# A change to a kernel

A Trainium2 kernel in Tile for eight cores. Each change is traced through the code before it is run; then its result is given, and at the end why.

## The inputs

From the reference program:

~~~python
D_MODEL = 2048
BATCH = 1
SEQ = 512
DEPTH = 1
GRID_W = 64
ROPE_THETA = 10000.0
Q_BLOCK = 128
EPS = 1e-6
HEAD_DIM = 128
HA = 8
HKV = 2
G_A = HA // HKV
HB = 8
QK_NOPE = 128
QK_ROPE = 64
V_DIM = 128
KV_RANK = 512
QK_B = QK_NOPE + QK_ROPE
W_QA = HA * HEAD_DIM
W_KA = HKV * HEAD_DIM
W_VA = HKV * HEAD_DIM
W_QB = HB * QK_B
W_CKV = KV_RANK
W_KPE = QK_ROPE
W_IN = W_QA + W_KA + W_VA + W_QB + W_CKV + W_KPE
MIX_A = HA * HEAD_DIM
MIX_B = HB * V_DIM
MIX_W = MIX_A + MIX_B
D_FF = 4 * D_MODEL
N_MOD = 6
kernel_name = "hybrid_gqa_mla_axialrope_block"
_drawn_inputs = setup_float32
def setup_float32(seed: int = 0) -> dict:
    key = jax.random.key(0)
    ks = jax.random.split(key, 20)
    f = jnp.float32
    def w(k, shape, fan_in):
        return jax.random.normal(k, shape, f) * (fan_in ** -0.5)
    def gain(k, shape):
        return 1.0 + 0.05 * jax.random.normal(k, shape, f)
    L = DEPTH
    return {
        "x": jax.random.normal(ks[0], (BATCH, SEQ, D_MODEL), f),
        "c": jax.random.normal(ks[1], (BATCH, D_MODEL), f),
        "w_ada": w(ks[2], (L, D_MODEL, N_MOD * D_MODEL), D_MODEL),
        "b_ada": 0.02 * jax.random.normal(ks[3], (L, N_MOD * D_MODEL), f),
        "g_pre_attn": gain(ks[4], (L, D_MODEL)),
        "w_in": w(ks[5], (L, D_MODEL, W_IN), D_MODEL),
        "g_q_a": gain(ks[6], (L, HEAD_DIM)),
        "g_k_a": gain(ks[7], (L, HEAD_DIM)),
        "g_ckv": gain(ks[8], (L, KV_RANK)),
        "w_kv_b": w(ks[9], (L, KV_RANK, HB * (QK_NOPE + V_DIM)), KV_RANK),
        "g_out_a": gain(ks[10], (L, MIX_A)),
        "g_out_b": gain(ks[11], (L, MIX_B)),
        "w_out": w(ks[12], (L, MIX_W, D_MODEL), MIX_W),
        "g_post_attn": gain(ks[13], (L, D_MODEL)),
        "g_pre_mlp": gain(ks[14], (L, D_MODEL)),
        "w_mlp_in": w(ks[15], (L, D_MODEL, D_FF), D_MODEL),
        "w_mlp_out": w(ks[16], (L, D_FF, D_MODEL), D_FF),
        "g_post_mlp": gain(ks[17], (L, D_MODEL)),
    }
def setup_float32(seed=0):
    import zlib
    import numpy as np
    out = dict(_drawn_inputs(seed))
    spreads = {}
    factors = {'g_pre_attn': 7.518,
     'g_q_a': 8.0,
     'g_k_a': 8.0,
     'g_ckv': 3.505,
     'g_out_a': 3.224,
     'g_out_b': 3.352}
    for name, (base, spread) in spreads.items():
        noise = np.random.default_rng([zlib.crc32(name.encode()), seed]).standard_normal(out[name].shape)
        drawn = base * np.exp(spread * noise) if base else spread * noise
        out[name] = __import__('jax').numpy.asarray(drawn.astype(out[name].dtype))
    for name, factor in factors.items():
        out[name] = (out[name] * factor).astype(out[name].dtype)
    return out
def setup_inputs():
    return {k: jnp.asarray(v).astype(jnp.bfloat16) for k, v in setup_float32(0).items()}
~~~

## The kernel

This version passes the check below.

~~~python
import numpy as np
import ml_dtypes
import concourse.bass as bass
from concourse import mybir
BF = mybir.dt.bfloat16
F32 = mybir.dt.float32
ALU = mybir.AluOpType
ACT = mybir.ActivationFunctionType
AX = mybir.AxisListType
RG = [list(range(8))]
ALL = ("core_a", "core_b", "hbm")
EPS = 1e-6
def input_shard_spec():
    return {
        "w_kv_b": (None, None, ALL),
        "w_mlp_in": (None, None, ALL),
        "w_mlp_out": (None, ALL, None),
    }
def _rope_np(dim):
    t = np.arange(512)
    row, col = (t // 64).astype(np.float32), (t % 64).astype(np.float32)
    half = dim // 2
    inv = np.float32(10000.0) ** (-np.arange(0, half, 2, dtype=np.float32) / np.float32(half))
    ar, ac = row[:, None] * inv, col[:, None] * inv
    ang = np.concatenate([ar, ar, ac, ac], axis=-1).astype(np.float32)
    def lay(a):
        d = a.shape[1] // 2
        a = a.reshape(4, 16, 8, 2 * d).transpose(0, 2, 1, 3).reshape(4, 128, 2 * d)
        return np.concatenate([a[:, :, 0:d // 2].transpose(1, 0, 2).reshape(128, -1), a[0, :, d:d + d // 2]], 1)
    return lay(np.cos(ang)).astype(np.float32), lay(np.sin(ang)).astype(np.float32)
def kernel(tc, ins, outs):
    nc = tc.nc
    V, S, G, T = nc.vector, nc.scalar, nc.gpsimd, nc.tensor
    out = outs[0]
    def gate(later, *earlier, sync=True):
        kind = mybir.DependencyClass.Sync if sync else mybir.DependencyClass.NoSync
        for e in earlier:
            tc.add_manual_dep(later.ins, e.ins.name, mybir.DependencyInfo(kind, mybir.DependencyReason.DATA), reason="pace")
    p = np.arange(128)
    ident = np.eye(128, dtype=np.float32)
    selY = np.zeros((128, 2, 32), np.float32)
    for t in range(2):
        for i in range(16):
            selY[np.arange(8) * 16 + i, t, t * 16 + i] = 1
    selX = np.zeros((8, 128, 2, 32), np.float32)
    for k in range(8):
        for t in range(2):
            for i in range(16):
                selX[k, 16 * k + i, t, 16 * t + i] = 1
    cb = np.concatenate([ident, selY.reshape(128, -1)], 1).astype(ml_dtypes.bfloat16)
    hh = ((p[:, None] % 16 == p[None, :] % 16) & (p[:, None] // 64 == p[None, :] // 64)).astype(np.float32)
    cosA, sinA = _rope_np(128)
    cosB, sinB = _rope_np(64)
    cf = np.concatenate([np.full((128, 1), 1 / 16, np.float32), hh], 1).astype(np.float32)
    ctab = np.concatenate([cosA, sinA, cosB, sinB], 1).astype(np.float32)
    d_cb = nc.inline_tensor(cb, name="c_bf")
    d_cf = nc.inline_tensor(cf, name="c_f32")
    d_tab = nc.inline_tensor(ctab, name="c_tab")
    d_sx = nc.inline_tensor(selX.reshape(1024, 64).astype(ml_dtypes.bfloat16), name="c_selx")
    pid = nc.sync.partition_id()
    pidg = nc.gpsimd.partition_id()
    import contextlib
    es = contextlib.ExitStack()
    with es:
        sb = es.enter_context(tc.sbuf_pool(name="sb", bufs=1))
        ovp = es.enter_context(tc.sbuf_pool(name="ov", bufs=1))
        psp = es.enter_context(tc.psum_pool(name="ps", bufs=1))
        K = 1024
        def ov(shape, dt, name, kb):
            return ovp.tile(shape, dt, name=name, tag=name, offset=int(kb * K))
        def st(shape, dt=BF, name=None, tag=None, bufs=1):
            return sb.tile(shape, dt, name=name, tag=tag or name, bufs=bufs)
        def ps(name, shape, dt=F32, tag="acc"):
            return psp.tile(shape, dt, name=name, tag=tag, bufs={"acc": 4, "tp": 2, "sm": 2}[tag])
        def xchg(pairs, stream, **kw):
            with tc.collective(replica_groups=RG, shared_outs=[o[:] for o, _ in pairs], sems=len(pairs), stream=stream) as cc:
                incs = [cc.remote_dma_broadcast_einops(o[:], i, remote_sem=s, **kw) for (o, i), s in zip(pairs, cc.sems)]
                trig = list(cc.triggers)
                for (o, _), s, n in zip(pairs, cc.sems, incs):
                    cc.wait_inc(s, n, acquire=[o[:]])
            return trig
        nc.scalar.preload_act_table_set("natural_log_exp_and_others")
        ET = mybir.EngineType
        es.enter_context(tc.manual_schedule(engines={ET.PE, ET.Activation, ET.DVE, ET.Pool}))
        DS = nc.sync.dma_start
        ct = st([128, 16], BF, "ct")
        DS(out=ct[:], in_=ins["c"][0, :].rearrange("(p j) -> p j", j=16))
        consb = st([128, 192], BF, "consb")
        DS(out=consb[:], in_=d_cb[:, :])
        x = ov([128, 4, 2048], BF, "x", 0)
        xin = ins["x"][0].rearrange("(t i s) d -> t s i d", i=16, s=8)
        DS(out=x[:, 0, :], in_=xin[0])
        consf = st([128, 129], F32, "consf")
        wa = ins["w_ada"][0].rearrange("(p j) n -> p j n", j=16)
        ada1 = [ov([128, 4, 512], BF, f"ada1_{k}", 64 + 4 * k) for k in range(4)]
        bsl = st([128, 6], BF, "bsl")
        ba = ins["b_ada"][0]
        for k in range(4):
            DS(out=ada1[k][:, :, 0:256], in_=wa[:, 4 * k:4 * k + 4, bass.ds(pid * 256, 256)])
            DS(out=ada1[k][:, :, 256:512], in_=wa[:, 4 * k:4 * k + 4, bass.ds(pid * 256 + 2048, 256)])
            if k == 0:
                DS(out=consf[:, 0:1], in_=d_cf[:, 0:1])
                DS(out=bsl[:, 0:2], in_=ba[bass.ds(pid * 256, 256)].rearrange("(j p) -> p j", p=128))
                DS(out=bsl[:, 2:4], in_=ba[bass.ds(pid * 256 + 2048, 256)].rearrange("(j p) -> p j", p=128))
                DS(out=bsl[:, 4:6], in_=ins["g_pre_attn"][0, bass.ds(pid * 256, 256)].rearrange("(j p) -> p j", p=128))
        for t in range(1, 4):
            DS(out=x[:, t, :], in_=xin[t])
        eps = st([128, 1], F32, "eps")
        V.memset(eps[:], EPS)
        ones = st([128, 128], BF, "ones")
        V.memset(ones[:], 1.0)
        identb = consb[:, 0:128]
        selYb = consb[:, 128:192].rearrange("p (t m) -> p t m", t=2)
        hhf = consf[:, 1:129]
        s16 = consf[:, 0:1]
        def rstd(o, ss, n, w):
            tmp = st([128, w], F32, "rstdtmp%d" % w, bufs=2)
            S.activation(tmp[:], ss, ACT.Ln, bias=eps[:, 0:1], scale=1.0 / n)
            S.activation(o, tmp[:], ACT.Exp, scale=-0.5)
        ca = st([128, 16], F32, "ca")
        ce = st([128, 16], F32, "ce")
        V.tensor_scalar(ce[:], ct[:], -1.0, 80.0, ALU.mult, ALU.min)
        S.activation(ce[:], ce[:], ACT.Exp)
        V.tensor_scalar(ce[:], ce[:], 1.0, None, ALU.add)
        V.reciprocal(ce[:], ce[:])
        V.tensor_tensor(ca[:], ce[:], ct[:], ALU.mult)
        chi = st([128, 16], BF, "chi")
        clo = st([128, 16], BF, "clo")
        V.tensor_copy(chi[:], ca[:])
        V.tensor_tensor(clo[:], ca[:], chi[:], ALU.subtract)
        chl = st([128, 16, 2], BF, "chl")
        V.tensor_copy(chl[:, :, 0], chi[:])
        V.tensor_copy(chl[:, :, 1], clo[:])
        crep = st([128, 16, 32], BF, "crep")
        V.tensor_copy(crep[:, :, 0:16], chi[:].unsqueeze(2).broadcast_to([128, 16, 16]))
        V.tensor_copy(crep[:, :, 16:32], clo[:].unsqueeze(2).broadcast_to([128, 16, 16]))
        def matvec(tiles, name):
            acc = ps("mv_" + name, [128, 512], tag="sm")
            for k in range(4):
                for q in range(4):
                    T.matmul(acc[32 * q:32 * q + 32, :], lhsT=crep[:, 4 * k + q, :], rhs=tiles[k][:, q, :],
                             start=(k == 0), stop=(k == 3))
            rows = ov([128, 512], F32, "mvrows" + name, {"b0": 147, "b1": 155.25}[name])
            V.tensor_copy(rows[:], acc[:])
            return rows
        n_ev = [0]
        def evac(o, i, scale=None, e=None):
            n_ev[0] += 1
            if e == "S" or (e is None and n_ev[0] % 2):
                if scale is None:
                    return S.copy(o, i)
                return S.activation(o, i, ACT.Copy, scale=scale)
            if scale is None:
                return V.tensor_copy(o, i)
            return V.tensor_scalar(o, i, scale, None, ALU.mult)
        xT = ov([128, 16, 512], BF, "xT", 16)
        ssx = st([128, 4], F32, "ssx")
        rx = st([128, 4], F32, "rx")
        junkx = ov([128, 2048], BF, "junkx", 32)
        junk = st([128, 512], BF, "junk")
        def xsq(t):
            S.activation(junkx[:], x[:, t, :], ACT.Square, accum_out=ssx[:, t:t + 1])
        def xtr(t, gs, e):
            for g in gs:
                tp = ps("xtp", [128, 4, 128], BF, tag="acc")
                for c in range(4):
                    T.transpose(tp[:, c, :], x[:, t, (4 * g + c) * 128:(4 * g + c + 1) * 128], identb)
                evac(xT[:, 4 * g:4 * g + 4, 128 * t:128 * t + 128], tp[:], e=e[g % len(e)])
        xsq(0)
        xtr(0, range(4), "V")
        mps = ps("mps", [128, 4, 2], tag="sm")
        for k in range(4):
            for q in range(4):
                for b in range(4):
                    mpsw = T.matmul(mps[:, b, :], lhsT=ada1[k][:, q, 128 * b:128 * b + 128], rhs=chl[:, 4 * k + q, :],
                                    start=(k + q + b == 0), stop=(k + q + b == 9))
        modp = st([128, 4], F32, "modp")
        V.tensor_tensor(modp[:], mps[:, :, 0], bsl[:, 0:4], ALU.add)
        V.tensor_tensor(modp[:], modp[:], mps[:, :, 1], ALU.add)
        modw = V.scalar_tensor_tensor(modp[:, 2:4], modp[:, 2:4], 1.0, bsl[:, 4:6], ALU.add, ALU.mult)
        modall = st([128, 8, 4], F32, "modall")
        xchg([(modall, modp[:])], None, repeat="R p f -> S p R f")
        for t in range(1, 4):
            xtr(t, range(4), "V")
            xsq(t)
        shbf = st([128, 16], BF, "shbf")
        V.tensor_copy(shbf[:].rearrange("p (r j) -> p r j", j=2), modall[:, :, 0:2])
        shrep = [shbf[:, c:c + 1].broadcast_to([128, 128]) for c in range(16)]
        W = ov([128, 16, 520], BF, "W", 96)
        wi = ins["w_in"][0].rearrange("(c p) n -> p c n", p=128)
        for k in range(2):
            cs = slice(8 * k, 8 * k + 8)
            for d in (DS(out=W[:, cs, 0:64], in_=wi[:, cs, bass.ds(pid * 64 + 1024, 64)]),
                      DS(out=W[:, cs, 64:128], in_=wi[:, cs, bass.ds(pid * 64 + 3072, 64)]),
                      DS(out=W[:, cs, 128:136], in_=wi[:, cs, bass.ds(pid * 8 + 3584, 8)])):
                gate(d, mpsw)
        gqk = st([128, 2, 128], BF, "gqk")
        DS(out=gqk[:, 0, :], in_=ins["g_q_a"][0, :].partition_broadcast(128))
        DS(out=gqk[:, 1, :], in_=ins["g_k_a"][0, :].partition_broadcast(128))
        selX_ = st([128, 2, 32], BF, "selX")
        DS(out=selX_[:].rearrange("p a b -> p (a b)"), in_=d_sx[bass.ds(pid * 128, 128), :])
        tab = ov([128, 480], F32, "tab", 112.5)
        DS(out=tab[:], in_=d_tab[:, :])
        DS(out=W[:, :, 136:264], in_=wi[:, :, bass.ds(pid * 128, 128)])
        DS(out=W[:, :, 264:520], in_=wi[:, :, bass.ds(pid * 192 + 1536, 256)])
        gcol = st([128, 2], BF, "gcol")
        DS(out=gcol[:, 0:1], in_=ins["g_out_a"][0, bass.ds(pid * 128, 128)].unsqueeze(1))
        DS(out=gcol[:, 1:2], in_=ins["g_out_b"][0, bass.ds(pid * 128, 128)].unsqueeze(1))
        gckv = st([128, 4], BF, "gckv")
        DS(out=gckv[:], in_=ins["g_ckv"][0].rearrange("(j p) -> p j", p=128))
        gcolf = st([128, 2], F32, "gcolf")
        gckvf = st([128, 4], F32, "gckvf")
        for c in range(16):
            evac(xT[:, c, :], xT[:, c, :], modall[:, c // 2, 2 + c % 2:3 + c % 2], e="V")
        rstd(rx[:], ssx[:], 2048, 4)
        gtab = [ov([128, 4, 128], F32, f"gtab{k}", 118.5 + 2 * k) for k in range(4)]
        def expand(E, o, k, d, g):
            f = d // 4
            k0 = k * 160 if d == 128 else 320 + k * 80
            row = tab[:, k0:k0 + 4 * f].rearrange("p (t f) -> p t f", f=f)
            col = tab[:, k0 + 4 * f:k0 + 5 * f].unsqueeze(1).broadcast_to([128, 4, f])
            for h, src in enumerate((row, col)):
                for w in range(2):
                    e = 2 * h + w
                    dst = o[:, :, f * e:f * e + f]
                    if g is None:
                        last = E.tensor_copy(dst, src)
                    else:
                        last = E.tensor_tensor(dst, src, g[:, f * e:f * e + f].unsqueeze(1).broadcast_to([128, 4, f]), ALU.mult)
            return last
        tB = [st([128, 4, 64], F32, f"tB{k}") for k in range(2)]
        t_cB, t_sB = tB[0][:], tB[1][:]
        psS = [ps(f"psS{t}", [128, 136]) for t in range(4)]
        bps = ps("bps", [128, 136], tag="sm")
        for c in range(16):
            T.matmul(bps[:], lhsT=shrep[c], rhs=W[:, c, 0:136], start=(c == 0), stop=(c == 15))
            for t in range(4):
                T.matmul(psS[t][:], lhsT=xT[:, c, 128 * t:128 * t + 128], rhs=W[:, c, 0:136], start=(c == 0), stop=(c == 15))
        bias = st([128, 456], F32, "bias")
        S.copy(bias[:, 0:136], bps[:])
        kvs = st([128, 4, 136], BF, "kvs")
        for t in range(4):
            kvw = V.scalar_tensor_tensor(kvs[:, t, :], psS[t][:], rx[:, t:t + 1], bias[:, 0:136], ALU.mult, ALU.add)
        kvg = ov([128, 8, 4, 136], BF, "kvg", 134.5)
        for m in range(2):
            expand(G, tB[m], m, 64, None)
        gtw = []
        for k in range(2):
            for m in range(2):
                gtw.append(expand(V, gtab[2 * k + m], m, 128, gqk[:, k, :]))
        kvtrig = xchg([(kvg, kvs[:])], None, repeat="R p t f -> S p R t f")
        def proj(c0, c1, nm, tag):
            bp = ps("b" + nm, [128, c1 - c0], tag="sm")
            for c in range(16):
                T.matmul(bp[:], lhsT=shrep[c], rhs=W[:, c, c0:c1], start=(c == 0), stop=(c == 15))
            S.copy(bias[:, c0:c1], bp[:])
            def run(t):
                acc = ps("p" + nm, [128, c1 - c0], tag=tag)
                for c in range(16):
                    T.matmul(acc[:], lhsT=xT[:, c, 128 * t:128 * t + 128], rhs=W[:, c, c0:c1], start=(c == 0), stop=(c == 15))
                return acc
            return run
        big = []
        def bulk(first=None, lag=3, **kw):
            d = DS(**kw)
            if first is not None:
                gate(d, first)
            if len(big) >= lag:
                gate(d, big[-lag])
            big.append(d)
            return d
        wkv = st([128, 4, 256], BF, "wkv")
        bulk(first=gtw[1], out=wkv[:], in_=ins["w_kv_b"][0].rearrange("(c p) n -> p c n", p=128))
        wo = ov([128, 2, 2048], BF, "wo", 126.5)
        for h in range(2):
            bulk(first=gtw[1], out=wo[:, h, :], in_=ins["w_out"][0, bass.ds(pid * 128 + 1024 * h, 128), :])
        bcol = st([128, 4, 2], BF, "bcol")
        gcol3 = st([128, 3, 2], BF, "gcol3")
        for k in range(2):
            DS(out=bcol[:, :, k], in_=ba.rearrange("(m d) -> m d", m=6)[2:6, bass.ds(pid * 256 + 128 * k, 128)].rearrange("m p -> p m"))
        for k, nm in enumerate(("g_post_attn", "g_pre_mlp", "g_post_mlp")):
            DS(out=gcol3[:, k, :], in_=ins[nm][0, bass.ds(pid * 256, 256)].rearrange("(j p) -> p j", p=128))
        DS(out=consf[:, 1:129], in_=d_cf[:, 1:129])
        ada2 = []
        for gcp in range(2):
            tiles = [ov([128, 4, 512], BF, f"ada2_{gcp}_{k}", 64 + 16 * gcp + 4 * k) for k in range(4)]
            for k in range(4):
                for mm in range(2):
                    off = 2048 * (2 + 2 * gcp + mm)
                    bulk(out=tiles[k][:, :, 256 * mm:256 * mm + 256], in_=wa[:, 4 * k:4 * k + 4, bass.ds(pid * 256 + off, 256)])
            ada2.append(tiles)
        W1 = [ov([128, 16, 256], BF, f"W1_{k}", 32 + 8 * k) for k in range(4)]
        w1in = ins["w_mlp_in"][0].rearrange("(c p) n -> p c n", p=128)
        def w1load(zw):
            for c in range(16):
                bulk(first={1: zw[0], 2: zw[0], 3: zw[4], 4: zw[5], 5: zw[5], 6: zw[5], 12: hsw[0], 13: hsw[0], 14: hsw[0]}.get(c), out=W1[c // 4][:, 4 * (c % 4):4 * (c % 4) + 4, :], in_=w1in[:, 4 * (c % 4):4 * (c % 4) + 4, 256 * (c // 4):256 * (c // 4) + 256])
        def rope(o, src, ctab_, stab_, D, E, ts, rs=None):
            n = len(ts)
            sl = slice(ts[0], ts[-1] + 1)
            a = st([128, 4, D], F32, "ropeA%d" % D, bufs=1)
            b = st([128, 4, D], F32, "ropeB%d" % D, bufs=1)
            if rs is None:
                E.tensor_tensor(a[:, 0:n], src[:, sl], ctab_[:, sl], ALU.mult)
                E.tensor_tensor(b[:, 0:n], src[:, sl], stab_[:, sl], ALU.mult)
            else:
                for t in ts:
                    E.scalar_tensor_tensor(a[:, t, :], src[:, t, :], rs[:, t:t + 1], ctab_[:, t, :], ALU.mult, ALU.mult)
                    E.scalar_tensor_tensor(b[:, t, :], src[:, t, :], rs[:, t:t + 1], stab_[:, t, :], ALU.mult, ALU.mult)
            f = D // 4
            av = a[:, 0:n].rearrange("p t (h w f) -> p (t h) w f", w=2, f=f)
            bv = b[:, 0:n].rearrange("p t (h w f) -> p (t h) w f", w=2, f=f)
            oview = o[:, sl].rearrange("p t (h w f) -> p (t h) w f", w=2, f=f)
            E.tensor_tensor(oview[:, :, 0, :], av[:, :, 0, :], bv[:, :, 1, :], ALU.subtract)
            E.tensor_tensor(oview[:, :, 1, :], av[:, :, 1, :], bv[:, :, 0, :], ALU.add)
        def tpose4(dst, src, D, e, ts=(0, 1, 2, 3)):
            tp = ps("tp4", [128, 512], BF, tag="tp")
            a, b = 128 * ts[0], 128 * ts[-1] + 128
            for t in ts:
                T.transpose(tp[0:D, 128 * t:128 * t + 128], src(t), identb)
            evac(dst[:, a:b], tp[0:D, a:b], e=e)
        qaf = ov([128, 4, 128], F32, "qaf", 144)
        qproja = proj(136, 264, "qa", "acc")
        ssq = st([128, 4], F32, "ssq")
        rq = st([128, 4], F32, "rq")
        scA = st([128, 4], F32, "scA")
        nscA = st([128, 4], F32, "nscA")
        qar = st([128, 4, 128], BF, "qar")
        def qap(t):
            acc = qproja(t)
            V.scalar_tensor_tensor(qaf[:, t, :], acc[:], rx[:, t:t + 1], bias[:, 136:264], ALU.mult, ALU.add)
            S.activation(junk[:, 0:128], qaf[:, t, :], ACT.Square, accum_out=ssq[:, t:t + 1])
        def qan(ts):
            sl = slice(ts[0], ts[-1] + 1)
            rstd(rq[:, sl], ssq[:, sl], 128, 2)
            S.activation(scA[:, sl], rq[:, sl], ACT.Copy, scale=128 ** -0.5)
            S.activation(nscA[:, sl], rq[:, sl], ACT.Copy, scale=-(128 ** -0.5))
            rope(qar, qaf, gtab[0], gtab[1], 128, V, ts)
        qap(0)
        qap(1)
        qan((0, 1))
        xown = st([128, 2, 512], BF, "xown")
        def xownf(hf, e):
            gp = ps("xo", [128, 512], tag="sm")
            for b in range(2):
                for t in range(2):
                    for a in range(2):
                        g, q = 2 * t + a, 2 * a + b
                        T.matmul(gp[32 * g:32 * g + 32, :], lhsT=selX_[:, b, :], rhs=x[:, 2 * hf + t, 512 * q:512 * q + 512], start=(b == 0), stop=(b == 1))
            evac(xown[:, hf, :], gp[:], e=e)
        qn = st([128, 4, 128], BF, "qn")
        qpf = ov([128, 4, 64], F32, "qpf", 146)
        qprojb = proj(264, 456, "qb", "acc")
        def qbp(t):
            acc = qprojb(t)
            V.scalar_tensor_tensor(qn[:, t, :], acc[:, 0:128], rx[:, t:t + 1], bias[:, 264:392], ALU.mult, ALU.add)
            V.scalar_tensor_tensor(qpf[:, t, :], acc[:, 128:192], rx[:, t:t + 1], bias[:, 392:456], ALU.mult, ALU.add)
        qbp(0)
        qpr = st([128, 4, 64], BF, "qpr")
        ckT = ov([128, 4, 512], BF, "ckT", 151)
        def ckt(c, e):
            tp = ps("tpc", [128, 512], BF, tag="acc")
            for t in range(4):
                for o in range(2):
                    T.transpose(tp[64 * o:64 * o + 64, 128 * t:128 * t + 128], kvg[:, 2 * c + o, t, 64:128], identb)
            evac(ckT[:, c, :], tp[:], gckvf[:, c:c + 1], e=e)
        ssc = st([128, 4], F32, "ssc")
        rc = st([128, 4], F32, "rc")
        def sscf(t):
            S.activation(junk[:, 0:512].rearrange("p (r c) -> p r c", r=8), kvg[:, :, t, 64:128], ACT.Square, accum_out=ssc[:, t:t + 1])
        grp = (pidg // 4) * 2
        kaf = ov([128, 4, 128], F32, "kaf", 149)
        va = st([128, 4, 128], BF, "va")
        kpf = st([128, 4, 64], F32, "kpf")
        G.tensor_copy(kaf[:].rearrange("p t (r c) -> p r t c", r=2), kvg[:, bass.ds(grp, 2), :, 0:64])
        G.tensor_copy(kpf[:].rearrange("p t (r c) -> p r t c", r=8), kvg[:, :, :, 128:136])
        G.tensor_copy(va[:].rearrange("p t (r c) -> p r t c", r=2), kvg[:, bass.ds(grp + 4, 2), :, 0:64])
        G.tensor_copy(gckvf[:], gckv[:])
        kpr = st([128, 4, 64], BF, "kpr")
        rope(kpr, kpf, t_cB, t_sB, 64, G, (0, 1, 2, 3))
        ssk = st([128, 4], F32, "ssk")
        rk = st([128, 4], F32, "rk")
        for t in range(4):
            S.activation(junk[:, 0:128], kaf[:, t, :], ACT.Square, accum_out=ssk[:, t:t + 1])
        rstd(rk[:], ssk[:], 128, 4)
        kar = st([128, 4, 128], BF, "kar")
        ckt(0, "V")
        ckt(1, "V")
        ckt(2, "S")
        ckt(3, "S")
        rope(kar, kaf, gtab[2], gtab[3], 128, V, (0, 1, 2, 3), rk)
        qaT = st([128, 512], BF, "qaT")
        kaT = st([128, 512], BF, "kaT")
        tpose4(qaT[:], lambda t: qar[:, t, :], 128, "V", (0, 1))
        qbp(1)
        rope(qpr, qpf, t_cB, t_sB, 64, G, (0, 1))
        for t in range(4):
            sscf(t)
        tpose4(kaT[:], lambda t: kar[:, t, :], 128, "V")
        rstd(rc[:], ssc[:], 512, 4)
        G.tensor_copy(gcolf[:], gcol[:])
        kvb = st([128, 4, 256], BF, "kvb")
        def kvmm(t, e):
            acc = ps("kvps", [128, 256], tag=("sm", "tp")[t % 2])
            for c in range(4):
                T.matmul(acc[:], lhsT=ckT[:, c, 128 * t:128 * t + 128], rhs=wkv[:, c, :], start=(c == 0), stop=(c == 3))
            evac(kvb[:, t, :], acc[:], rc[:, t:t + 1], e=e)
        kpT = st([64, 512], BF, "kpT")
        knT = st([128, 512], BF, "knT")
        qnT = st([128, 512], BF, "qnT")
        qpT = st([64, 512], BF, "qpT")
        grows = ov([128, 4, 512], BF, "grows", 122.5)
        msend = st([128, 4, 2], F32, "msend")
        msb = st([128, 4, 2], BF, "msb")
        mgb = st([128, 8, 4, 2], BF, "mgb")
        def gates_col(gcp, rows):
            mp = ps("mp", [128, 4], tag="tp")
            for k in range(4):
                T.matmul(mp[:, k:k + 1], lhsT=rows[:, 128 * k:128 * k + 128], rhs=s16, start=True, stop=True)
            V.tensor_tensor(msend[:, 2 * gcp:2 * gcp + 2, :].rearrange("p a b -> p (a b)"), mp[:], bcol[:, 2 * gcp:2 * gcp + 2, :].rearrange("p a b -> p (a b)"), ALU.add)
        def gates_send():
            V.tensor_copy(msb[:, 1, :], msend[:, 1, :])
            V.tensor_tensor(msb[:, 0, :], msend[:, 0, :], gcol3[:, 0, :], ALU.mult)
            V.scalar_tensor_tensor(msb[:, 2, :], msend[:, 2, :], 1.0, gcol3[:, 1, :], ALU.add, ALU.mult)
            zw.append(V.tensor_tensor(msb[:, 3, :], msend[:, 3, :], gcol3[:, 2, :], ALU.mult))
            xchg([(mgb, msb[:])], None, repeat="R p a b -> S p R a b")
        def gates_bc(m, e):
            gp = ps("gp", [128, 512])
            for j in range(4):
                for b in (1, 0):
                    for g in range(4):
                        n = 16 + 16 * b
                        T.matmul(gp[32 * g:32 * g + n, 128 * j:128 * j + 128], lhsT=mgb[:, 4 * (g % 2) + 2 * b + j // 2, m, j % 2:j % 2 + 1].broadcast_to([128, n]),
                                 rhs=identb, start=True, stop=True)
            evac(grows[:, m, :], gp[:], e=e)
        scB = 192 ** -0.5
        rls = st([128, 2, 4], F32, "rls")
        Ps, PTs, oTs, zrs = {}, {}, {}, {}
        def score(u):
            h, t = u // 4, u % 4
            qs = slice(128 * t, 128 * t + 128)
            s_ps = ps("s_ps", [128, 512])
            if h == 0:
                T.matmul(s_ps[:], lhsT=qaT[:, qs], rhs=kaT[:], start=True, stop=True)
            else:
                T.matmul(s_ps[:], lhsT=qnT[:, qs], rhs=knT[:], start=True, stop=False)
                T.matmul(s_ps[:], lhsT=qpT[:, qs], rhs=kpT[:], start=False, stop=True)
            mx = st([128, 1], F32, "mx", bufs=4)
            V.reduce_max(mx[:], s_ps[:], axis=AX.X)
            nm = st([128, 1], F32, "nm", bufs=4)
            V.tensor_scalar(nm[:], mx[:], nscA[:, t:t + 1] if h == 0 else -scB, None, ALU.mult)
            P = st([128, 512], BF, "P", bufs=4)
            ls = st([128, 1], F32, "ls", bufs=8)
            S.activation(P[:], s_ps[:], ACT.Exp, bias=nm[:, 0:1], scale=scA[:, t:t + 1] if h == 0 else scB, accum_out=ls[:, 0:1])
            Ps[u] = (P, ls)
        def trans(u, e):
            h, t = u // 4, u % 4
            P, ls = Ps[u]
            if t % 2 == 0:
                PTs[u // 2] = st([128, 4, 256], BF, "PT", bufs=2)
            tp = ps("tpp", [128, 4, 128], BF, tag="tp")
            for c in range(4):
                T.transpose(tp[:, c, :], P[:, 128 * c:128 * c + 128], identb)
            evac(PTs[u // 2][:, :, 128 * (t % 2):128 * (t % 2) + 128], tp[:], e=e)
            V.reciprocal(rls[:, h, t:t + 1], ls[:])
        def pv(g):
            h = g // 2
            o_ps = ps("o_ps", [128, 256], tag="sm")
            for c in range(4):
                T.matmul(o_ps[:], lhsT=va[:, c, :] if h == 0 else kvb[:, c, 128:256], rhs=PTs[g][:, c, :], start=(c == 0), stop=(c == 3))
            oT = st([128, 256], BF, "oT", bufs=3)
            sq = st([128, 256], BF, "sq", bufs=3)
            V.tensor_scalar(oT[:], o_ps[:], gcolf[:, h:h + 1], None, ALU.mult)
            S.activation(sq[:], o_ps[:], ACT.Square)
            zs = [ov([128, 2050], BF, f"zs{g}{tt}", (134.5, 134.5, 48, 100.25)[g] + 4.03125 * tt) for tt in range(2)]
            oTs[g] = (oT, sq, zs)
        def zproj(g, tt, tag="acc"):
            h = g // 2
            oT, sq, zs = oTs[g]
            t = 2 * (g % 2) + tt
            r = rls[:, h, t:t + 1]
            sp = ps("ssp", [128, 1], tag="tp")
            T.matmul(sp[:], lhsT=sq[:, 128 * tt:128 * tt + 128], rhs=ones[:, 0:1], start=True, stop=True)
            V.tensor_scalar(zs[tt][:, 2048:2049], sp[:], r, r, ALU.mult, ALU.mult)
            V.tensor_copy(zs[tt][:, 2049:2050], ones[:, 0:1])
            for n in range(4):
                acc = ps("zacc", [128, 512], tag=tag)
                T.matmul(acc[:], lhsT=oT[:, 128 * tt:128 * tt + 128], rhs=wo[:, h, 512 * n:512 * n + 512], start=True, stop=True)
                last = evac(zs[tt][:, 512 * n:512 * n + 512], acc[:], r)
            zw.append(last)
        zw, ztrig = [], []
        ZR = [[64, 68.0625, 72.125, 151], [79.9375, 83.96875, 112.5, 116.53125]]
        def zsend(hf):
            pairs = []
            for h in range(2):
                zs = oTs[2 * h + hf][2]
                zr = [ov([128, 2050], BF, f"zr{h}{hf}{tt}", ZR[hf][2 * h + tt]) for tt in range(2)]
                pairs += [(zr[tt], zs[tt][:]) for tt in range(2)]
                zrs[2 * h + hf] = zr
            ztrig.extend(xchg(pairs, "z", rearrange="R (S i) c -> S (R i) c"))
        def row_ss(src):
            ss = st([128, 1], F32, "rr", bufs=2)
            S.activation(junk[:], src, ACT.Square, accum_out=ss[:])
            return ss
        def row_sum(ss):
            hp = ps("hp", [128, 1], tag="tp")
            T.matmul(hp[:], lhsT=hhf, rhs=ss[:], start=True, stop=True)
            return hp
        def rstdb(o, ss, b):
            tmp = st([128, 1], F32, "rstdtmp1", bufs=2)
            S.activation(tmp[:], ss, ACT.Ln, bias=b[:, 0:1], scale=1.0 / 2048)
            S.activation(o, tmp[:], ACT.Exp, scale=-0.5)
        x1s, h2g, hsw = {}, {}, []
        htrig = []
        def post(hf):
            ssz = ps("ssz", [128, 2], tag="tp")
            psz = []
            for h in range(2):
                zr = zrs[2 * h + hf]
                pz = ps(f"pz{h}", [128, 512], tag="sm")
                def pzmm(tt):
                    for b in range(2):
                        for a in range(2):
                            g, q = 2 * tt + a, 2 * a + b
                            T.matmul(pz[32 * g:32 * g + 32, :], lhsT=selYb[:, b, :], rhs=zr[tt][:, 512 * q:512 * q + 512], start=(b == 0), stop=(b == 1))
                pzmm(0)
                for tt in range(2):
                    for b in range(2):
                        for g in (2 * tt, 2 * tt + 1):
                            T.matmul(ssz[32 * g:32 * g + 32, h:h + 1], lhsT=selYb[:, b, :], rhs=zr[tt][:, 2048:2049], start=(b == 0), stop=(b == 1))
                pzmm(1)
                psz.append(pz)
            za = ov([128, 512], F32, f"za{hf}", (149, 108.375)[hf])
            S.copy(za[:], psz[0][:])
            lab = st([128, 2], F32, "lab", bufs=2)
            S.activation(lab[:], ssz[:], ACT.Ln, bias=eps[:, 0:1], scale=1.0 / 1024)
            ebias = st([128, 1], F32, "ebias", bufs=2)
            V.tensor_scalar(ebias[:], ssz[:, 1:2], EPS / 1024, EPS * EPS, ALU.mult, ALU.add)
            rat = st([128, 1], F32, "rat", bufs=2)
            V.tensor_tensor(rat[:], lab[:, 1:2], lab[:, 0:1], ALU.subtract)
            S.activation(rat[:], rat[:], ACT.Exp, scale=0.5)
            zt = ov([128, 512], F32, f"zt{hf}", 155)
            zl = V.scalar_tensor_tensor(zt[:], za[:], rat[:, 0:1], psz[1][:], ALU.mult, ALU.add)
            zw.append(zl)
            yield
            rz = st([128, 1], F32, "rz", bufs=2)
            ss = row_ss(zt[:])
            V.tensor_tensor(zt[:], zt[:], grows[:, 0, :], ALU.mult)
            yield
            hp = row_sum(ss)
            rstdb(rz[:], hp[:], ebias)
            x1 = ov([128, 512], F32, f"x1_{hf}", 151 + 2 * hf)
            V.scalar_tensor_tensor(x1[:], zt[:], rz[:, 0:1], xown[:, hf, :], ALU.mult, ALU.add)
            x1s[hf] = x1
            r2 = st([128, 1], F32, "r2", bufs=2)
            ss = row_ss(x1[:])
            V.tensor_tensor(zt[:], x1[:], grows[:, 2, :], ALU.mult)
            yield
            hp = row_sum(ss)
            rstdb(r2[:], hp[:], eps)
            h2 = st([128, 512], BF, "h2", bufs=1)
            V.scalar_tensor_tensor(h2[:], zt[:], r2[:, 0:1], grows[:, 1, :], ALU.mult, ALU.add)
            yield
            tp = ps("h2tp", [128, 4, 128], BF, tag="tp")
            for j in range(4):
                T.transpose(tp[:, j, :], h2[:, 128 * j:128 * j + 128], identb)
            hs = st([128, 4, 128], BF, "h2s", bufs=2)
            for t in range(2):
                hl = V.tensor_copy(hs[:].rearrange("p j (q t i) -> p j q t i", q=4, t=2)[:, :, :, t, :], tp[:, :, 64 * t:64 * t + 64].rearrange("p j (q i) -> p j q i", q=4))
            hsw.append(hl)
            hg = ov([128, 8, 4, 128], BF, f"h2g{hf}", (88, 134.5)[hf])
            htrig.extend(xchg([(hg, hs[:])], "h", repeat="R p j f -> S p R j f"))
            h2g[hf] = hg
        uT = ov([128, 8, 512], BF, "uT", 142.5625)
        def mlp1(hf, m):
            acc = ps("uacc", [128, 256])
            for q in range(4):
                for j in range(4):
                    kc = 4 * q + j
                    T.matmul(acc[:].rearrange("p (r f) -> p r f", r=8), lhsT=W1[m // 2][:, kc, 128 * (m % 2):128 * (m % 2) + 128],
                             rhs=h2g[hf][:, :, j, 32 * q:32 * q + 32], start=(kc == 0), stop=(kc == 15))
            ur = st([128, 256], BF, "ur", bufs=2)
            S.activation(ur[:].rearrange("p (t r i) -> p r t i", t=2, r=8), acc[:].rearrange("p (r t i) -> p r t i", r=8, t=2), ACT.Relu)
            V.tensor_tensor(uT[:, m, 256 * hf:256 * hf + 256], ur[:], ur[:], ALU.mult)
        yrs, ypss = {}, {}
        yst, ylast = {}, [None]
        def ysend(tt):
            xchg([(yrs[1, n, tt], yst[1, n, tt][:]) for n in range(4)], "y", rearrange="R (S i) c -> S (R i) c")
        def mlp2(hf, n, tt, mid=None):
            if hf == 0:
                if tt == 0:
                    yst[hf, n] = ov([128, 2, 512], BF, f"ys{hf}{n}", 64 + 2 * n)
                dst = yst[hf, n][:, tt, :]
            else:
                yst[hf, n, tt] = ov([128, 512], BF, f"ys{hf}{n}{tt}", 64 + 2 * n + tt)
                dst = yst[hf, n, tt][:]
            t = 2 * hf + tt
            w = 256 if (hf, n, tt) == (1, 3, 1) else 512
            for c in range(0, 512, w):
                acc = ps("yacc", [128, w])
                for m in range(8):
                    T.matmul(acc[:], lhsT=uT[:, m, 128 * t:128 * t + 128], rhs=W2[m // 4][:, m % 4, 512 * n + c:512 * n + c + w], start=(m == 0), stop=(m == 7))
                    if m == 4 and mid is not None:
                        next(mid, None)
                ylast[0] = evac(dst[:, c:c + w], acc[:], e="V" if w < 512 else None)
            if hf == 1:
                yrs[hf, n, tt] = ov([128, 512], BF, f"yr{hf}{n}{tt}", 72 + 2 * n + tt)
            elif tt == 1:
                yr = ov([128, 2, 512], BF, f"yr{hf}{n}", 72 + 2 * n)
                xchg([(yr, yst[hf, n][:])], "y", rearrange="R (S i) t c -> S (R i) t c")
                for k in range(2):
                    yrs[hf, n, k] = yr[:, k, :]
        def ysum(hf, ns, tts):
            if (hf, tts[0]) not in ypss:
                yps = ps(f"Y{hf}{tts[0]}", [128, 512], tag="sm")
                for tt in tts:
                    ypss[hf, tt] = yps
            for n in ns:
                for tt in tts:
                    g, b = 2 * tt + n // 2, n % 2
                    T.matmul(ypss[hf, tt][32 * g:32 * g + 32, :], lhsT=selYb[:, b, :], rhs=yrs[hf, n, tt] if hf == 0 else yrs[hf, n, tt][:], start=(b == 0), stop=(b == 1))
        def final(hf, tts):
            lo, hi = 64 * tts[0], 64 * tts[-1] + 64
            sl = slice(lo, hi)
            nm = f"{hf}{tts[0]}"
            yps = ypss[hf, tts[0]]
            ry = st([128, 1], F32, "ry", bufs=2)
            ss = st([128, 1], F32, "rr", bufs=2)
            S.activation(junk[sl, :], yps[sl, :], ACT.Square, accum_out=ss[sl, :])
            of = ov([128, 512], F32, f"of{nm}", 104 + 2 * (hf + tts[0]))
            V.tensor_tensor(of[sl, :], yps[sl, :], grows[sl, 3, :], ALU.mult)
            yield
            hp = ps("hp", [128, 1], tag="tp")
            T.matmul(hp[sl, :], lhsT=hhf[sl, sl], rhs=ss[sl, :], start=True, stop=True)
            tmp = st([128, 1], F32, "rstdtmp1", bufs=2)
            S.activation(tmp[sl, :], hp[sl, :], ACT.Ln, bias=eps[sl, 0:1], scale=1.0 / 2048)
            S.activation(ry[sl, :], tmp[sl, :], ACT.Exp, scale=-0.5)
            r0 = 256 * hf + 128 * tts[0]
            w = 256 if (hf, tts[0]) == (1, 1) else 512
            pairs = []
            for c in range(0, 512, w):
                ob = ov([128, w], BF, f"ob{nm}{c}", 110 + hf + tts[0] + c / 512)
                V.scalar_tensor_tensor(ob[sl, :], of[sl, c:c + w], ry[sl, 0:1], x1s[hf][sl, c:c + w], ALU.mult, ALU.add)
                og = ov([128, 8, w], BF, f"og{nm}{c}", ((112.5, 134.5)[hf] if tts[0] == 0 else 32) + 8 * c / 512)
                pairs.append((og[sl], ob[sl, :]))
            xchg(pairs, "o", repeat="R p f -> S p R f")
            if (hf, tts[0]) == (1, 0):
                yield
            for k, (og, _) in enumerate(pairs):
                for j, tt in enumerate(tts):
                    for q in range(4):
                        eng = (nc.sync, nc.scalar)[q % 2] if tts == [1] else nc.sync
                        c = 512 * q + k * w
                        d = eng.dma_start(out=out[0, r0 + 128 * j:r0 + 128 * j + 128, c:c + w].rearrange("(i r) c -> i r c", r=8),
                                      in_=og[64 * j + 16 * q:64 * j + 16 * q + 16, :, :])
                        if (hf, tts[0]) == (1, 0):
                            gate(d, ylast[0])
        W2 = [ov([128, 4, 2048], BF, f"W2_{k}", 16 * k) for k in range(2)]
        w2in = ins["w_mlp_out"][0].rearrange("(c p) n -> p c n", p=128)
        def w2load(k):
            for m in range(4):
                bulk(first=htrig[-1] if k == 0 and m < 3 else None, out=W2[k][:, m, :], in_=w2in[:, 4 * k + m, :])
        score(0)
        kvmm(0, "S")
        kvmm(1, "S")
        score(1)
        kvmm(2, "V")
        kvmm(3, "V")
        tpose4(kpT[:], lambda t: kpr[:, t, :], 64, "S")
        tpose4(qnT[:], lambda t: qn[:, t, :], 128, "V", (0, 1))
        tpose4(qpT[:], lambda t: qpr[:, t, :], 64, "V", (0, 1))
        tpose4(knT[:], lambda t: kvb[:, t, 0:128], 128, "S")
        trans(0, "V")
        score(4)
        trans(1, "V")
        score(5)
        rows0 = matvec(ada2[0], "b0")
        pv(0)
        xownf(0, "S")
        trans(4, "S")
        zproj(0, 0)
        trans(5, "V")
        pv(2)
        zproj(0, 1)
        rows1 = matvec(ada2[1], "b1")
        zproj(2, 0)
        gates_col(0, rows0)
        zproj(2, 1)
        zsend(0)
        gates_col(1, rows1)
        gates_send()
        p0, p1 = post(0), post(1)
        qap(2)
        next(p0, None)
        gates_bc(0, "V")
        gates_bc(2, "S")
        next(p0, None)
        gates_bc(1, "S")
        next(p0, None)
        qap(3)
        next(p0, None)
        xownf(1, "S")
        next(p0, None)
        w1load(zw)
        w2load(0)
        qan((2, 3))
        qbp(2)
        tpose4(qaT[:], lambda t: qar[:, t, :], 128, "V", (2, 3))
        score(2)
        score(3)
        qbp(3)
        w2load(1)
        rope(qpr, qpf, t_cB, t_sB, 64, G, (2, 3))
        mlp1(0, 0)
        trans(2, "S")
        trans(3, "V")
        tpose4(qnT[:], lambda t: qn[:, t, :], 128, "S", (2, 3))
        tpose4(qpT[:], lambda t: qpr[:, t, :], 64, "V", (2, 3))
        pv(1)
        score(6)
        score(7)
        mlp1(0, 1)
        zproj(1, 0)
        trans(6, "S")
        trans(7, "V")
        mlp1(0, 2)
        zproj(1, 1)
        pv(3)
        mlp1(0, 3)
        zproj(3, 0)
        mlp1(0, 4)
        zproj(3, 1)
        zsend(1)
        gates_bc(3, "S")
        for m in range(5, 8):
            mlp1(0, m)
        next(p1, None)
        for k in range(4):
            mlp2(0, k // 2, k % 2)
            next(p1, None)
        for k in range(4):
            mlp2(0, 2 + k // 2, k % 2)
        mlp1(1, 0)
        mlp1(1, 1)
        ysum(0, range(4), [0, 1])
        f0 = final(0, [0, 1])
        next(f0, None)
        mlp1(1, 2)
        next(f0, None)
        for m in range(3, 8):
            mlp1(1, m)
        for n in range(4):
            mlp2(1, n, 0)
        ysend(0)
        mlp2(1, 0, 1)
        ysum(1, range(4), [0])
        f1 = final(1, [0])
        next(f1, None)
        mlp2(1, 1, 1, f1)
        mlp2(1, 2, 1)
        mlp2(1, 3, 1)
        ysend(1)
        next(f1, None)
        ysum(1, range(3), [1])
        ysum(1, [3], [1])
        for _ in final(1, [1]):
            pass
~~~

## The check

Each version is built for the chip and then run in the instruction-level simulator with its race detector on. The run must end, and the outputs must be finite and agree with the reference within bounds. A version can fail by a data race, a semaphore race, a deadlock, NaN or inf, wrong values, a read of memory that it has not written, or a refusal by the build. The simulator fills memory that was never written with NaN and refuses most reads of bytes that still belong to an earlier tile. Tile gives a tile its slot at its first write; tiles of one tag take their slots in the order in which the code first writes them, while other ready work may be reordered; a deadlock over slots is found when the kernel is built.

## Change 1, to the kernel above

~~~diff
--- before.py
+++ after.py
@@ -635,7 +635,7 @@
             S.activation(tmp[sl, :], hp[sl, :], ACT.Ln, bias=eps[sl, 0:1], scale=1.0 / 2048)
             S.activation(ry[sl, :], tmp[sl, :], ACT.Exp, scale=-0.5)
             r0 = 256 * hf + 128 * tts[0]
-            w = 256 if (hf, tts[0]) == (1, 1) else 512
+            w = 512
             pairs = []
             for c in range(0, 512, w):
                 ob = ov([128, w], BF, f"ob{nm}{c}", 110 + hf + tts[0] + c / 512)
@@ -647,11 +647,10 @@
                 yield
             for k, (og, _) in enumerate(pairs):
                 for j, tt in enumerate(tts):
-                    for q in range(4):
+                    for q in range(2):
                         eng = (nc.sync, nc.scalar)[q % 2] if tts == [1] else nc.sync
-                        c = 512 * q + k * w
-                        d = eng.dma_start(out=out[0, r0 + 128 * j:r0 + 128 * j + 128, c:c + w].rearrange("(i r) c -> i r c", r=8),
-                                      in_=og[64 * j + 16 * q:64 * j + 16 * q + 16, :, :])
+                        d = eng.dma_start(out=out[0, r0 + 128 * j:r0 + 128 * j + 128, 1024 * q:1024 * q + 1024].rearrange("(i r) (b c) -> b i r c", r=8, b=2),
+                                          in_=og[64 * j + 32 * q:64 * j + 32 * q + 32, :, :].rearrange("(b i) r c -> b i r c", b=2))
                         if (hf, tts[0]) == (1, 0):
                             gate(d, ylast[0])
         W2 = [ov([128, 4, 2048], BF, f"W2_{k}", 16 * k) for k in range(2)]
~~~

### Trace

1. Hunk one sets `w = 512` for every call of `final`. For (1,1) this turns two half-width `ob`/`og` tiles and two exchange pairs into one of each. Hunk two replaces four stores of 16 partitions by two stores of 32. The DRAM side becomes `"(i r) (b c) -> b i r c"` and the SBUF side `"(b i) r c -> b i r c"`, both with b=2. This applies to all three calls.

2. Space for (1,1). `ob11 0` sits at 110+1+1 = 112 KiB and takes 512*2 = 1 KiB, so 112 to 113; before, two halves stood at 112 and 112.5. `og` sits at 32 KiB and takes 8*512*2 = 8 KiB, so 32 to 40; before, two 4 KiB tiles stood at 32 and 36. `of11` is at 104+4 = 108 to 110. The byte footprint is unchanged.

3. Does the exchange still count properly? `sems=len(pairs)` becomes 1, `zip(pairs, cc.sems, incs)` has one entry, and one `wait_inc` acquires the whole `og[sl]`. The f0 and f1 calls already used one pair. The vector operand `ob[sl, :]` is `[64, 512]`, with matching `of[sl, 0:512]` and `x1s[hf][sl, 0:512]`. Nothing is left unwaited.

4. Are the logical indices right? Old: q in 0..3, partitions 64j+16q, columns 512q. New q=0: b=0 gives partitions 64j..64j+15 to columns 0..511, and b=1 gives 64j+16..64j+31 to 512..1023. New q=1: 64j+32.. to columns 1024..2047. With j=1, q=1 the slice is 96..127, the last. Both shapes are [2, 16, 8, 512]. Rows are r0+128j+8i+r as before, so each output element is named exactly once.

5. For (1,1), `tts == [1]`, j is 0 and `sl` is 64..127, while `og` is indexed from 64*j = 0. The (1,0) call also uses j=0. Does the broadcast land in rows 0..63 for (1,1)? The destination is `og[sl]` iterated through `pairs`, so `pairs` carries that slice already and its row 0 is partition 64. Slices 0..31 and 32..63 stay inside it.

6. Engine choice: with q in 0..1, sync takes q=0 and scalar q=1 for `tts == [1]`; the others use sync. `gate(d, ylast[0])` for (1,0) still covers each store. Ordering holds.

7. Is the SBUF operand legal as a pattern? The source dims are, in partitions and elements: b steps 16 partitions with count 2, i steps one partition with count 16, r steps 512 with count 8, c steps 1 with count 512. Dim 0 is b. Dim i, a later dim, steps whole partitions. The old source had partitions in dim 0 alone.

8. Could b and i fold into one dim of 32 partitions? On the SBUF side alone, 16 times one row equals the b step, so by the arithmetic of the steps yes, which does not show that the build folds them. On the DRAM side b steps 512 elements and i steps 8*2048 = 16384, which do not fold, so matching the sides element by element keeps b and i separate. No printed line folds them.

9. The Trainium skill, in its DMA rules, names an SBUF-side pattern whose non-leading dim steps whole partitions: it builds, but the partition comes from dim 0 only and later steps run inside that partition's row. Reading the store that way for f0: `og` starts at 112.5 KiB of the pool, its row is 8 KiB, and i=1 reads 120.5 to 128.5 in the same partition, where `grows` (122.5) and other tiles lie. i=15 starts at 112.5+120 = 232.5 KiB, beyond the 224 KiB the SBUF page gives as backed per partition. Only i=0 of each b reads what was intended.

10. Is the result only wrong values? The later i trips leave the tile in every store, and the last leaves backed memory for f0 (112.5) and for f1 at 134.5. For (1,1) at 32 KiB, i=15 starts at 152 KiB and meets other tiles. The out-of-bounds read comes in the first store group, ahead of any comparison of outputs. If the simulator instead resolved the pattern flatly over partitions, step 4 shows the values would be right; the printed lines do not settle that.

11. Space, counts, logical indices and gates close. The one fault is the split partition dim in the source of every output store. By the chip's rule it reads outside `og` and past the partition's end, first in f0's store. The forecast is a read outside the tile or out of bounds, with the flat reading as the remaining chance of a pass.

Verdict before the run: it reads memory that it has not written, or goes out of bounds (chance of passing: 36 in 100).

### Result

The version read memory that it had not written, or went out of bounds.

~~~text
concourse.bass_interp.WorkerFailure: Worker process crashed during simulation: 1 (exit code 1), 2 (exit code 1), 3 (exit code 1), 5 (exit code 1), 6 (exit code 1), 8 (exit code 1)
Worker 1 raised ValueError: og000_2034: access pattern [[65536, 2], [512, 128], [1, 512]] at element offset 0, with 2-byte elements, spans bytes [0, 131072) of each partition, counted from the tensor's first byte there, but the tensor's bytes there are [0, 8192). On trn2 a run past the end does not wrap into the next partition: it lands on whatever is allocated after the tensor in the same one. Keep the access inside the tensor, or allocate one tensor that covers the whole range
(The other workers' errors are in this exception's `raised`, and on stderr.)
~~~

## Why change 1 failed

Another version passed the same check. Against the failing version:

~~~diff
--- before.py
+++ after.py
@@ -650,7 +650,7 @@
                     for q in range(2):
                         eng = (nc.sync, nc.scalar)[q % 2] if tts == [1] else nc.sync
                         d = eng.dma_start(out=out[0, r0 + 128 * j:r0 + 128 * j + 128, 1024 * q:1024 * q + 1024].rearrange("(i r) (b c) -> b i r c", r=8, b=2),
-                                          in_=og[64 * j + 32 * q:64 * j + 32 * q + 32, :, :].rearrange("(b i) r c -> b i r c", b=2))
+                                          in_=og[64 * j + 32 * q:64 * j + 32 * q + 32, :, :])
                         if (hf, tts[0]) == (1, 0):
                             gate(d, ylast[0])
         W2 = [ov([128, 4, 2048], BF, f"W2_{k}", 16 * k) for k in range(2)]
~~~

The rule is stated by the Trainium skill's DMA rules: an SBUF-side pattern takes its partitions from dim 0 alone, and later dims step inside that partition's row. The message applies it: it counts the later dims as bytes of each partition, and says that a run past the tensor's end does not wrap into the next partition.

`og[64 * j + 32 * q:64 * j + 32 * q + 32, :, :].rearrange("(b i) r c -> b i r c", b=2)` makes b dim 0 and leaves i as a partition step in a later dim. One row of `og` for f0 is 8*512 = 4096 elements, or 8192 bytes. So b steps 16*4096 = 65536, i steps 4096 with count 16, and r steps 512 with count 8. i and r merge, since 8*512 = 4096, into the message's `[512, 128]`. The span is 128*512*2 = 131072 bytes against 8192. Element offset 0 of `og000` is f0's store with j=0, q=0.

The repair drops the `rearrange`, so all 32 partitions stand in dim 0. The source order, 32 partitions then r then c, is still b, i, r, c, as in the DRAM view, and each partition stays within its 8192 bytes. That cures the fault.

A chip would be harmed too: the skill says this builds, runs and mis-addresses, measured on trn2. The stores would put foreign bytes in `out` (not run).

The trace in hindsight. The forecast was right for the right cause. Step 7 decided it by finding i, a later dim, stepping partitions; step 9 followed it to the reads outside `og`, in f0's store, where the message stops.

Step 8 is false in its reason: "so matching the sides element by element keeps b and i separate". The passing version gives the same four-dim DRAM view a source of 32 partitions by 8 by 512, so the DRAM side forces no split; the `rearrange` alone made it.

Recounted: 8 KiB rows, 112.5+120 = 232.5 and 32+120 = 152 hold. The doubt in step 10 about a flat reading is settled: the simulator bounds each partition.

To carry over. When stores over adjacent partition blocks are merged into one DMA, write out the SBUF operand's step and count per dim: only dim 0 may step partitions, so a `(b i)` split of the partition dim is wrong even where its flat indices are right.
